# A change to a kernel

A Trainium2 kernel in raw Bass. Each change is traced through the code before it is run; then its result is given, and at the end why.

## The inputs

From the reference program:

~~~python
D_MODEL = 1024
BATCH = 1
SEQ = 512
DEPTH = 1
H_A = 8
DQK_A = D_MODEL // 16
DV_A = D_MODEL // 8
QK_A = H_A * DQK_A
V_A = H_A * DV_A
CHUNK = 64
CONV_K = 4
H_B = 8
HD_B = D_MODEL // 8
W_B = H_B * HD_B
QBLK = 128
D_FF = 4 * D_MODEL
EPS = 1e-6
IN_SIZES = (QK_A, QK_A, V_A, V_A, H_A, H_A, W_B, W_B, W_B, D_MODEL, D_MODEL)
IN_COLS = sum(IN_SIZES)
N_MIXERS = 2
RMS_EPS = 1e-6
GN_EPS = 1e-6
NEG_INF = -1e30
NSA_HEADS = 16
NSA_HEAD_DIM = 64
NSA_KV_GROUPS = 4
NSA_Q_PER_GROUP = NSA_HEADS // NSA_KV_GROUPS
NSA_WIDTH = NSA_HEADS * NSA_HEAD_DIM
NSA_KV_WIDTH = NSA_KV_GROUPS * NSA_HEAD_DIM
CMP_BLOCK = 32
CMP_STRIDE = 16
CMP_HIDDEN = 256
SLC_BLOCK = 64
SLC_TOPN = 16
SLC_Q_BLOCK = 32
WIN_SIZE = 512
WIN_Q_BLOCK = 128
FORCED_SCORE = 1e3
NSA_PROJ = NSA_WIDTH + 6 * NSA_KV_WIDTH + 3 * NSA_HEADS + 3 * NSA_WIDTH
REL_BUCKETS = 32
REL_MAX_DIST = 128
RET_HEADS = 4
RET_QK_DIM = 256
RET_V_DIM = 512
RET_QK_WIDTH = RET_HEADS * RET_QK_DIM
RET_CHUNK = 128
def setup_inputs(seed=0):
    out = dict(first_inputs(seed))
    for name, value in second_inputs(seed + 1).items():
        if name != "x":
            out[name + "_2"] = value
    return out
def setup_inputs(seed=0):
    import zlib
    import numpy as np
    out = dict(_drawn_inputs(seed))
    spreads = {}
    factors = {'b_gate': 8.0, 'sb_q_norm_g': 3.121, 'sb_k_norm_g': 2.911, 'nsa_cmp_k_pos_2': 2.681}
    for name, (base, spread) in spreads.items():
        noise = np.random.default_rng([zlib.crc32(name.encode()), seed]).standard_normal(out[name].shape)
        drawn = base * np.exp(spread * noise) if base else spread * noise
        out[name] = __import__('jax').numpy.asarray(drawn.astype(out[name].dtype))
    for name, factor in factors.items():
        out[name] = (out[name] * factor).astype(out[name].dtype)
    return out
~~~

## The kernel

This version passes the check below. Parts that the changes do not touch are left out, as marked.

~~~python
from contextlib import ExitStack
import numpy as np
import concourse.bass as bass
from concourse import mybir
ALU = mybir.AluOpType
ACT = mybir.ActivationFunctionType
AX_X = mybir.AxisListType.X
F32 = mybir.dt.float32
F32R = mybir.dt.float32r
P = 128
S = 512
D = 1024
TB = S // P
KT = D // P
SLAB = 256
WIDE = 512
HALF_K = KT // 2
# ... lines 18 to 20 left out
EPS = 1e-6
HA = 8
# ... lines 23 to 26 left out
HN = 16
# ... lines 28 to 33 left out
BUCKETS = 32
NEG = -1e30
QA, KA, VA, OA, IF = 0, 512, 1024, 2048, 3072
QB, KB, VB, GA, GB = 3088, 4112, 5136, 6160, 7184
NQ, NKC, NVC, NKS, NVS, NKW, NVW, NG, NZ = 0, 1024, 1280, 1536, 1792, 2048, 2304, 2560, 2608
CAUSAL_AT = (0, 512, 1024, 896)
CAUSAL_W = (512, 384, 256, 128)
# ... lines 41 to 44 left out
V_MIX, V_MLP, V_PRE, V_MNORM, V_CONV, V_BGATE, V_POSK, V_POSV, V_QN, V_KN, V_ROWS = (
    0, 8, 16, 24, 32, 64, 80, 96, 112, 113, 114)
C_ID, C_TRI, C_NEG, C_MIN, C_STRIP, C_VALID, C_ALL = 0, 128, 256, 384, 512, 592, 596
REV = S + P
COPIES = 16
OH_REV, OH_W = 1024, 1024 + REV
VEC_PARTS = (("mix_g", (V_MIX, 8)), ("mlp_g", (V_MLP, 8)), ("pre_g", (V_PRE, 8)),
             ("mnorm_g", (V_MNORM, 8)), ("conv_w", (V_CONV, 32)), ("b_gate", (V_BGATE, 16)),
             ("pos_k", (V_POSK, 16)), ("pos_v", (V_POSV, 16)), ("qn_g", (V_QN, 1)), ("kn_g", (V_KN, 1)))
SYNC_VECS = 5
# ... lines 55 to 74 left out
class Order:
    def __init__(self, eng, sem):
        self.eng, self.sem, self.n, self.shift = eng, sem, 0, 0
    def link(self, ins):
        ins.then_inc(self.sem, 1)
        self.n += 1
        self.eng.wait_ge(self.sem, self.n + self.shift)
def program(nc, a, out):
    with ExitStack() as ctx:
        def sem(name):
            return ctx.enter_context(nc.semaphore(name))
        base = -(-nc.sbuf_base // 64) * 64
        top = [base]
        def sb(name, shape, dt=F32, at=None):
            size = int(np.prod(shape[1:])) * 4
            if at is None:
                at = top[0]
                top[0] += -(-size // 32) * 32
                assert top[0] <= nc.sbuf_usable_end, (name, top[0])
            return nc.alloc_sbuf_tensor_at(name, shape, dt, offset=at)
        x_sb = sb("x_sb", [P, TB, D])
        act_hi = sb("act_hi", [P, KT, S], F32R)
        act_lo = sb("act_lo", [P, KT, S], F32R)
        w_raw = [sb(f"w_raw{i}", [P, KT, SLAB]) for i in range(2)]
        w_hi = [sb(f"w_hi{i}", [P, KT, SLAB], F32R) for i in range(2)]
        w_lo = [sb(f"w_lo{i}", [P, KT, SLAB], F32R) for i in range(2)]
        arena = top[0]
        K16 = 16384
# ... lines 103 to 108 stand in the diff
        q_b = sb("q_b", [P, HB, S], at=arena + 3 * K16)
        k_b = sb("k_b", [P, HB, S], at=arena + 4 * K16)
        v_b = sb("v_b", [P, TB, D], at=arena + K16)
        y_hi = sb("y_hi", [P, KT, S], F32R, at=arena + 3 * K16)
        y_lo = sb("y_lo", [P, KT, S], F32R, at=arena + 4 * K16)
# ... lines 114 to 165 left out
        vec_rows = sb("vec_rows", [V_ROWS, P])
        vec = sb("vec", [P, V_ROWS])
        bif = sb("bif", [32 + HA, 1])
        ones_row = sb("ones_row", [HA, S], at=arena + 3 * K16)
        u_col = sb("u_col", [P, TB, HA])
        ssq = sb("ssq", [P, 4, TB])
        rstd = sb("rstd", [P, 4, TB])
# ... lines 173 to 180 left out
        table = sb("table", [BUCKETS + 1, HN])
# ... lines 182 to 185 left out
        onehot = sb("onehot", [BUCKETS + 1, OH_W], at=t1 + 4096)
        bias_rev_sb = sb("bias_rev_sb", [HN, 640], at=t1 + 4096 + 4 * OH_W)
        bias_fwd_sb = sb("bias_fwd_sb", [P, 8, HN], at=t1 + 4096 + 4 * OH_W + 2560)
# ... lines 189 to 200 left out
        ps_g = ctx.enter_context(nc.psum_tensor("ps_g", [P, 2, 512], F32))
        ps_z = ctx.enter_context(nc.psum_tensor("ps_z", [P, 1536], F32))
        ps_t = ctx.enter_context(nc.psum_tensor("ps_t", [P, 1536], F32))
        ident = cst[:, C_ID:C_ID + P]
        def col(v, k):
            return vec[:, v + k:v + k + 1]
        def row_picker(i, rows_):
# ... lines 208 to 213 stand in the diff
        raw_landed = [sem(f"raw_landed{i}") for i in range(2)]
        hi_done = sem("hi_done")
        lo_done = sem("lo_done")
        tile_ready = sem("tile_ready")
        half_done = sem("half_done")
# ... lines 219 to 224 left out
        vec_t = sem("vec_t")
        vec_ready = sem("vec_ready")
        sq_done = sem("sq_done")
        var_ready = sem("var_ready")
        std_ready = sem("std_ready")
        xn_ready = sem("xn_ready")
        norm_done = sem("norm_done")
        norm_hi = sem("norm_hi")
        norm_lo = sem("norm_lo")
# ... lines 234 to 282 left out
        nsa_in = sem("nsa_in")
        oh_mm = sem("oh_mm")
        oh_cp = sem("oh_cp")
# ... lines 286 to 319 left out
        W, NW = a["w_in"], a["nsa_w_in"]
        slabs = []
        def add(kind, mat, col0, n, row0=0, w=SLAB):
            first = len(slabs)
# ... lines 324 to 338 stand in the diff
        N_GA = add("ga", W, GA, 4)
        N_GB = add("gb", W, GB, 4)
        N_WO = add_wide("wo", a["w_out"], 0, 2)
        N_MLP = len(slabs)
        for quarter in range(4):
            add("up", a["w_up"], quarter * D, 4)
            for p in range(PRODUCTS):
                slabs.append((None, quarter, 0, WIDE, "down", p, None))
        N_NQ = add("nq", NW, NQ, 4)
# ... lines 348 to 357 left out
        N_ZW = add_wide("zw", NW, NZ + 8 * SLAB, 2)
        N_NO = add_wide("no", a["nsa_w_out"], 0, 2)
        N_ALL = len(slabs)
        MLP_SLABS = 4 + PRODUCTS
        SB_CUT = 4
# ... lines 363 to 369 stand in the diff
            return slabs[n][3] // P if slabs[n][4] in FEATURE else TB
        def k_half(n):
            return slabs[n][6]
        def take(kind, bank=None):
            if bank is None:
                bank = (taken[0] + taken[1]) % 2
# ... lines 376 to 400 left out
        tile_of[N_ALL] = len(kinds)
# ... lines 402 to 413 left out
        for kind in kinds:
# ... lines 415 to 427 left out
        def end_tile(n):
            return tile_of[n] + tiles_of(n)
        def bank(t):
            g = bank_of[t]
            return ps_g[:, g, :] if g < 2 else ps_z[:, (g - 2) * 512:(g - 1) * 512]
        def free(t):
            return tile_free[bank_of[t]]
        def wait_tile_free(eng, t):
            eng.wait_ge(free(t), turn_of[t] + 1)
# ... lines 437 to 460 left out
        def slab_view(buf, n):
            if k_half(n) is None and slabs[n][4] != "down":
                return buf[:, :, 0:slabs[n][3]]
            return buf[:].rearrange("p k n -> p (k n)").rearrange("p (k n) -> p k n", n=WIDE)
        def split_hi(act, n):
            if n >= N_ALL:
                return
            b = n % 2
            wait_raw(act, n)
            if n >= 2:
                wait_slab_used(act, n - 2)
            nc.scalar.activation(slab_view(w_hi[b], n), slab_view(raw(n), n), ACT.Copy).then_inc(hi_done, 1)
        def split_lo(dve, n):
            if n >= N_ALL:
                return
            b = n % 2
            dve.wait_ge(hi_done, n + 1)
            nc.vector.tensor_tensor(slab_view(w_lo[b], n), slab_view(raw(n), n),
                                    slab_view(w_hi[b], n).bitcast(F32), ALU.subtract).then_inc(lo_done, 1)
# ... lines 480 to 501 left out
        def mm_half(pe, n, i, first_tile=None, hi=act_hi, lo=act_lo, activation_ready=None):
            t, b, k0 = tile_of[n] + i, n % 2, k_half(n) * HALF_K
            pe.wait_ge(lo_done, n + 1)
            if k_half(n) == 0:
                wait_bank(pe, t)
            m = slice(i * P, (i + 1) * P)
            wh, wl = slab_view(w_hi[b], n), slab_view(w_lo[b], n)
            for k in range(k0, k0 + HALF_K):
                if activation_ready is not None and i == 0:
                    activation_ready(k)
                if first_tile is not None and i == 0:
                    wait_tile_free(pe, first_tile + k)
                for j, (act, w) in enumerate(((hi, wh), (hi, wl), (lo, wh))):
                    mm = nc.tensor.matmul(bank(t), act[:, k, m], w[:, k - k0, :], start=(k == 0 and j == 0),
                                          stop=(k == KT - 1 and j == 2))
            if k_half(n) == 1:
                mm.then_inc(tile_ready, 1)
            elif i == TB - 1:
                mm.then_inc(half_done, 1)
        def mm_slab(pe, n, first_tile=None, hi=act_hi, lo=act_lo, activation_ready=None):
            for i in range(tiles_of(n)):
                if k_half(n) is None:
                    mm_tile(pe, n, i, hi, lo, activation_ready=activation_ready)
                else:
                    mm_half(pe, n, i, first_tile, hi, lo, activation_ready=activation_ready)
# ... lines 527 to 531 left out
        def feature_tiles(pe, n, src, block_ready, between=None, before=None, late=None):
            t0 = norm_tile_of[n]
            def turn(b, ks):
                for k in ks:
                    mm = nc.tensor.transpose(feature_bank(n, k)[:, b * P:(b + 1) * P],
                                             src(b)[:, k * P:(k + 1) * P], ident)
                    if b == TB - 1:
                        mm.then_inc(tile_ready if k < 2 else norm_done, 1)
            for j in range(TB - 1):
                block_ready(j)
                if j == 0 and before is not None:
                    wait_tile_free(pe, tile_of[before])
                    wait_tile_free(pe, tile_of[before] + 1)
                if late is None:
                    turn(j, range(2, KT))
                elif j == 0:
                    turn(j, (2, 3, 5, 6))
                else:
                    if j == 1:
                        turn(j, (2, 3, 5, 6))
                        late()
                        turn(0, (4, 7))
                    turn(j, (4, 7) if j == 1 else range(2, KT))
            if between is not None:
                between()
            for k in (0, 1):
                wait_bank(pe, t0 + k)
                for j in range(TB - 1):
                    turn(j, (k,))
            block_ready(TB - 1)
            turn(TB - 1, range(KT))
# ... lines 563 to 569 stand in the diff
        def tile_done(eng, t):
            eng.wait_ge(tile_ready, t + 1)
        def after_act(eng, t, k):
            eng.wait_ge(ev_act, act_count[t] + k)
        def after_dve(eng, t, k):
            eng.wait_ge(ev_dve, dve_count[t] + k)
        def act_feature_tile(act, n, k, which, gain):
# ... lines 577 to 583 stand in the diff
        def dve_feature_tile(dve, n, k, which, gain):
            t = norm_tile_of[n] + k
# ... lines 586 to 592 stand in the diff
            else:
                ins = nc.vector.scalar_tensor_tensor(act_lo[:, k, :], src, col(gain, k), hi, ALU.mult,
                                                     ALU.subtract)
            ins.then_inc(free(t) if k < 2 else norm_lo, 1)
        def act_evacuate(act, n, i):
            kind, s = slabs[n][4], slabs[n][5]
            t = tile_of[n] + i
# ... lines 600 to 609 left out
            if kind in ("va", "vb"):
                dst = v_a if kind == "va" else v_b
                nc.scalar.copy(dst[:, i, cols], bank(t)[:, 0:slabs[n][3]]).then_inc(done, 1)
            elif kind == "qb":
                dst = q_b[:, f, :] if f < HB else k_b[:, f - HB, :]
                nc.scalar.copy(dst, ps_g[:, g, :]).then_inc(done, 1)
# ... lines 616 to 619 left out
            elif kind == "gb":
# ... lines 621 to 623 left out
                nc.scalar.copy(y_hi[:, f, :], ev_t[:, g, :]).then_inc(ev_act, 1)
# ... lines 625 to 652 left out
            elif kind == "no":
                after_act(act, t, -1)
                nc.scalar.activation(ev_t[:, g, :], bank(t), ACT.Square,
                                     accum_out=ssq_y[:, i, s:s + 1]).then_inc(ev_act, 1)
# ... lines 657 to 665 left out
        def dve_evacuate(dve, order, n, i):
# ... lines 667 to 672 left out
            if kind == "conv":
# ... lines 674 to 678 left out
                for back in (1, 2, 3):
                    w = col(V_CONV, 8 * (3 - back) + f)
                    ins = nc.vector.scalar_tensor_tensor(y[:, back:S], ps[:, 0:S - back], w,
# ... lines 682 to 715 left out
            elif kind == "nz":
# ... lines 717 to 720 left out
                if branch == 0:
                    nc.vector.tensor_tensor(o_a[:, i, c], o_a[:, i, c], e, ALU.mult).then_inc(done, 1)
# ... lines 723 to 740 left out
        def dve_slab(dve, order, n):
# ... lines 742 to 746 left out
            for i in range(tiles_of(n)):
                dve_evacuate(dve, order, n, i)
                if i == 0 and token_major:
                    split_lo(dve, n + 1)
        def act_slab(act, n):
            split_hi(act, n + 1)
# ... lines 753 to 759 stand in the diff
            for p, (j0, j1) in enumerate(NORM_PARTS[which], parts_before(which)):
                for j in range(j0, j1):
                    block_there(j)
                    ins = nc.scalar.activation(xn[j][:], x_sb[:, j, :], ACT.Square,
                                               accum_out=ssq[:, which, j:j + 1])
                ins.then_inc(sq_done, 1)
                act.wait_ge(var_ready, p + 1)
                nc.scalar.activation(rstd[:, which, j0:j1], ssq[:, which, j0:j1],
                                     ACT.Sqrt).then_inc(std_ready, 1)
        def dve_rms(dve, order, which):
            parts, first = NORM_PARTS[which], parts_before(which)
            def mean_square(p):
                if p < len(parts):
                    dve.wait_ge(sq_done, first + p + 1)
                    v = ssq[:, which, parts[p][0]:parts[p][1]]
                    nc.vector.tensor_scalar(v, v, 1.0 / D, EPS, ALU.mult, ALU.add).then_inc(var_ready, 1)
            mean_square(0)
            for p, (j0, j1) in enumerate(parts):
                dve.wait_ge(std_ready, first + p + 1)
                r = rstd[:, which, j0:j1]
                order.link(nc.vector.reciprocal(r, r))
                for j in range(j0, j1):
                    nc.vector.tensor_scalar(xn[j][:], x_sb[:, j, :], rstd[:, which, j:j + 1], None,
# ... lines 783 to 788 stand in the diff
            return prod_count(q, p, i)
        def down_operand(p):
            if p == M6:
                return mix2_parts
            j = 0 if p in (M1, M5, M3) else 1
            half = slice(0, HALF_S) if p in (M1, M2, M3, M7) else slice(HALF_S, S)
# ... lines 795 to 809 left out
        def _(sp):
            def load_slab(n):
                mat, row0, col0, w, _, _, kh = slabs[n]
                b = raw_of[n]
                if raw_before[n] is not None:
                    sp.wait_ge(lo_done, raw_before[n] + 1)
                if kh is not None:
                    src = mat[row0:row0 + HALF_K * P, col0:col0 + w].rearrange("(k p) n -> p k n", p=P)
                    sp.dma_start(slab_view(w_raw[b], n), src).then_inc(raw_landed[b], 16)
                    return
                parts = ((0, 0, 32), (32, HA, w - 32)) if n == N_IF else ((0, 0, w),)
                for at, skip, m in parts:
                    src = mat[row0:row0 + D, col0 + skip:col0 + skip + m]
# ... lines 823 to 835 stand in the diff
                if q == 0:
                    sp.wait_ge(tile_ready, tile_of[N_MLP] - 2)
                else:
                    last_split = {0: M6, 1: M4, 2: M5, 3: M3}[i]
                    sp.wait_ge(lo_done, N_MLP + MLP_SLABS * (q - 1) + 4 + last_split + 1)
                    if i == 0:
                        sp.wait_ge(mixed_w, 4 * q)
                src = down_rows[:, q, i % 2, :, WIDE * (i // 2):WIDE * (i // 2 + 1)]
                sp.dma_start(down_raw[i][:], src).then_inc(down_in[i], 16)
# ... lines 845 to 860 left out
            for n in range(N_NQ, N_ALL):
                if n == N_KC:
                    wait_tile_free(sp, tile_of[N_NQ] - 1)
# ... lines 864 to 869 left out
                if n == N_NO:
                    sp.wait_ge(s_pv, 32)
                    sp.dma_start(gain_bc[:], a["post_gain"].partition_broadcast(P)).then_inc(gain_in, 16)
                load_slab(n)
            out_rows = out.rearrange("(b p) n -> p b n", p=P)
            for b in range(TB):
                sp.wait_ge(out_ready, b + 1)
                sp.dma_start(out_rows[:, b, :], xo[:, b, :]).then_inc(out_done, 16)
            sp.wait_ge(out_done, 16 * TB)
        @block.tensor
        def _(pe):
# ... lines 881 to 914 stand in the diff
                return nc.tensor.matmul(ps_t[at:at + HB, 1024:1536], row_picker(f // 2, HB), ev_t[:, f % 2, :],
                                        start=(f < 2), stop=(f >= 14), skip_group_check=True)
            for h in range(HA):
# ... lines 918 to 925 stand in the diff
                for b in range(TB):
                    at, w = CAUSAL_AT[b], CAUSAL_W[b]
                    for j, q in enumerate((a_q_hi, a_q_lo)):
                        mm = nc.tensor.matmul(ps_z[:, at:at + w], a_keys[:, b * P:(b + 1) * P],
                                              q[:, b * P:S], start=(j == 0), stop=(j == 1))
                mm.then_inc(a_scores, 1)
# ... lines 932 to 939 stand in the diff
                    at, w = CAUSAL_AT[b], CAUSAL_W[b]
                    mm = nc.tensor.matmul(ps_t[:, 512 + b * P:1024], v_a[:, b, h * P:(h + 1) * P],
                                          decay[:, at:at + w], start=(b == 0), stop=(b == TB - 1))
                nc.tensor.matmul(ps_t[0:HA, 1024:1024 + P], row_picker(h, HA), decay[:, 0:P],
# ... lines 944 to 961 left out
            def sb_values(h):
# ... lines 963 to 965 left out
                if h == 0:
                    wait_tile_free(pe, end_tile(N_VB + 3) - 2)
                    wait_tile_free(pe, end_tile(N_VB + 3) - 1)
# ... lines 969 to 1017 left out
            def down_product(q, p):
# ... lines 1019 to 1022 left out
                wh, wl = slab_view(w_hi[n % 2], n), slab_view(w_lo[n % 2], n)
# ... lines 1024 to 1221 left out
            for i in (1, 2, 3):
                mm_half(pe, N_ZW, i)
            for n in range(N_ZW + 1, N_NO):
                mm_slab(pe, n)
            feature_tiles(pe, N_NO, lambda b: o_a[:, b, :],
                          lambda b: wait_tile_free(pe, tile_of[N_NO - 1] + b), before=N_NO - 1)
            for n in range(N_NO, N_NO + 4):
                mm_slab(pe, n, activation_ready=features_ready(pe, n, 3) if n == N_NO else None)
# ... lines 1230 to 1241 stand in the diff
                    act.wait_ge(ev_act, act_count[end_tile(N_QA + 3)])
                else:
                    act.wait_ge(a_scores, h)
                nc.scalar.copy(a_keys[half:half + 64, :], qk_a[half:half + 64, 4 + ft, :])
# ... lines 1246 to 1266 stand in the diff
                if f >= 2:
                    act.wait_ge(a_ssq, f // 2 + f % 2)
                src = q_b[:, f, :] if f < HB else k_b[:, f - HB, :]
                wait_tile_free(act, tile_of[N_QB] + f)
                nc.scalar.activation(ev_t[:, f % 2, :], src, ACT.Square).then_inc(b_sq, 1)
            for h in range(HA):
                n = N_QB + h
# ... lines 1274 to 1292 left out
                nc.scalar.activation(num_sq[:], ps_t[:, 512:1024], ACT.Square).then_inc(a_num, 1)
# ... lines 1294 to 1296 left out
            nc.scalar.activation(rows[2][:], ps_t[0:HA, 1024:1536], ACT.Abs).then_inc(den_abs, 1)
# ... lines 1298 to 1418 left out
            def exps(u):
                act.wait_ge(s_max, u + 1)
                for b in range(TB):
                    p = probs[u % 2][:, ROWS_AT[b]:ROWS_AT[b] + ROWS_W[b]]
                    ins = nc.scalar.activation(p, p, ACT.Exp, bias=rneg[:, u % 2, b:b + 1],
                                               accum_out=rsum[:, u % 2, b:b + 1])
# ... lines 1425 to 1452 left out
            for u in range(32):
# ... lines 1454 to 1456 left out
                nc.scalar.copy(probs_t[:, 0:512], ps_t[:, 0:512]).then_inc(s_ta, 1)
# ... lines 1458 to 1475 left out
            for n in range(N_NO, N_ALL):
                split_hi(act, n + 1)
                for i in range(0 if k_half(n) == 0 else tiles_of(n)):
                    act_evacuate(act, n, i)
                    if n == N_ALL - 1:
                        act.wait_ge(var_ready, parts_before(3) + i + 1)
                        r = rstd[:, 3, i:i + 1]
                        nc.scalar.activation(r, r, ACT.Sqrt).then_inc(std_ready, 1)
# ... lines 1484 to 1502 stand in the diff
                dve.wait_ge(a_qk_hi, h + 1)
                nc.vector.tensor_tensor(a_keys[other, :], qk_a[own, 4 + ft, :],
                                        a_keys[own, :].bitcast(F32), ALU.subtract)
                for to in (own, other):
# ... lines 1507 to 1522 stand in the diff
                    order.link(nc.vector.tensor_tensor(rows[1][:], rows[1][:], rows[0][:], ALU.subtract))
                    order.link(nc.vector.tensor_tensor_scan(rows[2][:], ones_row[:], rows[1][:], 0.0,
                                                            ALU.mult, ALU.add))
                    nc.vector.tensor_tensor(rows[3][:], rows[3][:], rows[2][:], ALU.subtract)\
                        .then_inc(u_ready, 1)
                    dve.wait_ge(u_ready, 1)
                    order.link(nc.vector.tensor_tensor_scan(rows[0][:], rows[3][:], rows[3][:], 0.0,
# ... lines 1530 to 1538 stand in the diff
            for h in range(HA):
                split_lo(dve, N_QB + h + 1)
                dve.wait_ge(a_scores, h + 1)
                dve.wait_ge(a_masked, h + 1)
                nc.vector.scalar_tensor_tensor(decay[:], ps_z[:, 0:CAUSAL], DQK ** -0.5, decay[:], ALU.mult,
                                               ALU.mult).then_inc(a_probs, 1)
                if h < HA - 1:
                    a_lo(h + 1)
            def normalize(h):
                for e, (t, gain) in enumerate(((q_b, gq_s[:]), (k_b, col(V_KN, 0)))):
                    i = bc_load(h, e)
                    dve.wait_ge(bc_in[i % 8], 16 * (i // 8 + 1))
                    nc.vector.scalar_tensor_tensor(t[:, h, :], t[:, h, :], gain, bc[i % 8][:], ALU.mult,
                                                   ALU.mult).then_inc(b_normed, 1)
# ... lines 1553 to 1561 left out
            nc.vector.scalar_tensor_tensor(stats[32:32 + HA, :], ps_t[32:32 + HA, 1024:1536], 1.0 / P,
                                           den_sq[32:32 + HA, :], ALU.mult, ALU.add).then_inc(stat_sums, 1)
            dve.wait_ge(stat_roots, 1)
            nc.vector.reciprocal(stats[:], stats[:]).then_inc(stats_done, 1)
# ... lines 1566 to 1569 left out
            for h in range(HB):
# ... lines 1571 to 1582 left out
                for b in range(TB):
                    zd = ps_z[:, CAUSAL_AT[b]:CAUSAL_AT[b] + P]
                    ins = nc.vector.tensor_tensor(zd, zd, cst[:, C_MIN:C_MIN + P], ALU.min)
# ... lines 1586 to 1701 left out
            def cmp_logits(b):
# ... lines 1703 to 1708 left out
                for gg in range(2):
                    at = 512 * (b % 2) + 4 * gg * 2 * CPAD
                    ins = nc.vector.tensor_tensor(
# ... lines 1712 to 1748 left out
            for b in range(TB):
# ... lines 1750 to 1757 left out
                for e, ps in enumerate(cmp_outputs(b)):
                    ins = nc.vector.tensor_tensor(
# ... lines 1760 to 1763 left out
            for u in range(32):
# ... lines 1765 to 1779 left out
                for c, back in ((0, 1), (1, -1)):
# ... lines 1781 to 1785 left out
                    ins = nc.vector.tensor_tensor(
# ... lines 1787 to 1797 left out
            for b in range(TB):
# ... lines 1799 to 1801 left out
                nc.vector.tensor_scalar(r, r, 1.0 / D, EPS, ALU.mult, ALU.add).then_inc(var_ready, 1)
                dve.wait_ge(std_ready, parts_before(3) + b + 1)
                order.link(nc.vector.reciprocal(r, r))
                wait_tile_free(dve, tile_of[N_ALL - 1] + b)
                nc.vector.scalar_tensor_tensor(xo[:, b, :], y2[:, b, :], r, x_sb[:, b, :],
                                               ALU.mult, ALU.add).then_inc(out_ready, 1)
        @block.gpsimd
        def _(pool):
# ... lines 1810 to 1816 left out
            for name, (r0, k) in VEC_PARTS[SYNC_VECS:]:
                pool.dma_start(vec_rows[r0:r0 + k, :], a[name]).then_inc(vec_in_pool, 16)
            for c in range(2):
                pool.dma_start(bif[32 * c:32 * c + HA, :], a["b_if"][HA * c:HA * (c + 1), :])\
# ... lines 1821 to 1826 stand in the diff
            pool.dma_start(a["bias_fwd"].rearrange("(c p) h -> p c h", p=P), bias_fwd_sb[:])\
                .then_inc(bias_out, 16)
            def load_m(h):
                pool.dma_start(m_bc[h % 2][:], a["m_rows"][h].partition_broadcast(P)).then_inc(m_in[h % 2], 16)
            pool.wait_ge(const_in, 16)
# ... lines 1832 to 1839 left out
            for h in range(HA):
# ... lines 1841 to 1847 left out
                s0, s1, s2, s3 = (decay[:, CAUSAL_AT[b]:CAUSAL_AT[b] + CAUSAL_W[b]] for b in range(TB))
# ... lines 1849 to 1913 left out
            def key_lo(c):
# ... lines 1915 to 1917 left out
                for to in (0, 64):
                    ins = nc.gpsimd.tensor_tensor(k_lo[c % 2][to:to + 64, :], keys[half:half + 64, g // 2, :],
# ... lines 1920 to 1937 left out
DRAM = dict(
# ... lines 1939 to 1942 left out
    mix_g=("norm_mix_g", (8, P)), mlp_g=("norm_mlp_g", (8, P)), pre_g=("pre_norm_gain_2", (8, P)),
# ... lines 1944 to 1948 left out
def build(nc, inputs):
# ... lines 1950 to 1957 left out
    table = np.asarray(inputs["rel_bias_table_2"])
# ... lines 1959 to 1973 left out
~~~

## The check

Each version is built for the chip and then run in the instruction-level simulator with its race detector on. The run must end, and the outputs must be finite and agree with the reference within bounds. A version can fail by a data race, a semaphore race, a deadlock, NaN or inf, wrong values, a read of memory that it has not written, or a refusal by the build. The simulator fills memory that was never written with NaN and refuses most reads of bytes that still belong to an earlier tile.

## Change 1, to the kernel above

~~~diff
--- before.py
+++ after.py
@@ -103,6 +103,7 @@
         top[0] += 6 * K16
         xn = [sb(f"xn{b}", [P, D], at=arena + 2 * K16 + 4096 * b if b < 3
                  else arena + 5 * K16) for b in range(TB)]
+        gain_row = sb("gain_row", [1, D], at=arena + 4 * K16)
         qk_a = sb("qk_a", [P, 8, S], at=arena)
         v_a = sb("v_a", [P, TB, D], at=arena + K16)
         y_f = sb("y_f", [P, 8, S], at=arena + 2 * K16)
@@ -208,6 +209,15 @@
             at = C_STRIP + 39 - i
             return cst[:, at:at + rows_]
         const_in = sem("const_in")
+        gain_row_in = sem("gain_row_in")
+        ones_set = sem("ones_set")
+        gain_spread = sem("gain_spread")
+        first_w_in = sem("first_w_in")
+        first_w_hi = sem("first_w_hi")
+        first_w_lo = sem("first_w_lo")
+        first_t = sem("first_t")
+        first_hi = sem("first_hi")
+        first_lo = sem("first_lo")
         x_in = [sem(f"x_in{b}") for b in range(TB)]
         vec_in = sem("vec_in")
         vec_in_pool = sem("vec_in_pool")
@@ -324,15 +334,16 @@
             for i in range(n):
                 slabs.append((mat, row0, col0 + i * w, w, kind, i, None))
             return first
-        def add_wide(kind, mat, col0, n, row0=0):
+        def add_wide(kind, mat, col0, n, row0=0, s0=0):
             first = len(slabs)
-            for i in range(n):
+            for i in range(s0, s0 + n):
                 for half in range(2):
                     slabs.append((mat, row0 + half * HALF_K * P, col0 + i * WIDE, WIDE, kind, i, half))
             return first
+        N_VA = add_wide("va", W, VA, 1)
+        N_IF = add("if", W, IF, 1, w=P)
         N_QA = add("conv", W, QA, 4)
-        N_IF = add("if", W, IF, 1, w=P)
-        N_VA = add_wide("va", W, VA, 2)
+        N_VA2 = add_wide("va", W, VA, 1, s0=1)
         N_QB = add("qb", W, QB, 8)
         N_VB = add_wide("vb", W, VB, 2)
         N_OA = add("oa", W, OA, 4)
@@ -363,7 +374,7 @@
         FEATURE = {"conv", "if", "ng", "qb", "oa", "ga", "gb", "up", "nq", "nkc", "nvc", "nks", "nkw"}
         BY_ACT = {"norm": 1, "conv": 1, "no": 1, "oa": 1, "ga": 1, "gb": 2, "up": 3, "nz": 1, "zw": 1}
         BY_DVE = {"gb": 1}
-        norm_before = {N_QA, N_MLP, N_NQ, N_NO}
+        norm_before = {N_MLP, N_NQ, N_NO}
         tile_of, norm_tile_of, half_of, kinds = {}, {}, {}, []
         bank_of, turn_of, taken = [], [], [0] * 4
         def tiles_of(n):
@@ -563,7 +574,7 @@
         def features_ready(pe, n, which):
             def wait(k):
                 if k >= 2:
-                    pe.wait_ge(norm_lo, 6 * which + k - 1)
+                    pe.wait_ge(norm_lo, 6 * (which - 1) + k - 1)
                 elif k == 1:
                     wait_tile_free(pe, norm_tile_of[n] + 1)
             return wait
@@ -577,7 +588,7 @@
             if k < 2:
                 tile_done(act, norm_tile_of[n] + k)
             else:
-                act.wait_ge(norm_done, 6 * which + k - 1)
+                act.wait_ge(norm_done, 6 * (which - 1) + k - 1)
             scale = 1.0 if gain is None else col(gain, k)
             nc.scalar.activation(act_hi[:, k, :], feature_bank(n, k), ACT.Copy,
                                  scale=scale).then_inc(ev_act if k < 2 else norm_hi, 1)
@@ -586,7 +597,7 @@
             if k < 2:
                 after_act(dve, t, 1)
             else:
-                dve.wait_ge(norm_hi, 6 * which + k - 1)
+                dve.wait_ge(norm_hi, 6 * (which - 1) + k - 1)
             src, hi = feature_bank(n, k), act_hi[:, k, :].bitcast(F32)
             if gain is None:
                 ins = nc.vector.tensor_tensor(act_lo[:, k, :], src, hi, ALU.subtract)
@@ -753,7 +764,7 @@
             if k_half(n) != 0:
                 for i in range(tiles_of(n)):
                     act_evacuate(act, n, i)
-        NORM_PARTS = (((0, 1), (1, 3), (3, 4)), ((0, 3), (3, 4)), ((0, 3), (3, 4)))
+        NORM_PARTS = (((0, 1), (1, 2), (2, 3), (3, 4)), ((0, 3), (3, 4)), ((0, 3), (3, 4)))
         def parts_before(which):
             return sum(len(parts) for parts in NORM_PARTS[:which])
         def act_rms(act, which, block_there):
@@ -783,6 +794,13 @@
                                             ALU.mult).then_inc(xn_ready, 1)
                     if j == (j0 if which else j1 - 1):
                         mean_square(p + 1)
+        FIRST_BANKS = ((ps_z[:, 1024:1536], ps_t[:, 0:512]), (ps_t[:, 512:1024], ps_t[:, 1024:1536]))
+        def first_bank(b, j):
+            return FIRST_BANKS[j][b % 2]
+        def first_blocks(t, b, j):
+            return t[:, 4 * j:4 * j + 4, b * P:(b + 1) * P]
+        def first_pieces(buf, e):
+            return slab_view(buf, N_VA)[:, 2 * e:2 * e + 2, :]
         def prod_count(q, p, i):
             return 2 * (PRODUCTS * q + p) + i + 1
         def added(q, p, i):
@@ -823,13 +841,17 @@
                     sp.dma_start(w_raw[b][:, :, at:at + m], src.rearrange("(k p) n -> p k n", p=P))\
                         .then_inc(raw_landed[b], 16)
             x_rows = a["x"].rearrange("(b p) n -> p b n", p=P)
-            for b in range(TB):
+            sp.dma_start(x_sb[:, 0, :], x_rows[:, 0, :]).then_inc(x_in[0], 16)
+            first_rows = W[0:HALF_K * P, VA:VA + WIDE].rearrange("(k p) n -> p k n", p=P)
+            sp.dma_start(first_pieces(w_raw[0], 0), first_rows[:, 0:2, :]).then_inc(first_w_in, 16)
+            sp.dma_start(first_pieces(w_raw[0], 1), first_rows[:, 2:4, :]).then_inc(raw_landed[0], 16)
+            for b in range(1, TB):
                 sp.dma_start(x_sb[:, b, :], x_rows[:, b, :]).then_inc(x_in[b], 16)
-            for name, (r0, k) in VEC_PARTS[:SYNC_VECS]:
-                sp.dma_start(vec_rows[r0:r0 + k, :], a[name]).then_inc(vec_in, 16)
-            for n in range(N_MLP):
-                if n == 1:
-                    sp.wait_ge(raw_landed[0], 16)
+            for n in range(1, N_MLP):
+                if n == 2:
+                    sp.wait_ge(first_w_lo, 1)
+                    for name, (r0, k) in VEC_PARTS[:SYNC_VECS]:
+                        sp.dma_start(vec_rows[r0:r0 + k, :], a[name]).then_inc(vec_in, 16)
                 load_slab(n)
             down_rows = a["w_down"].rearrange("(q h k p) n -> p q h k n", h=2, k=HALF_K, p=P)
             def load_down(q, i):
@@ -881,34 +903,70 @@
             def turn_vectors():
                 pe.wait_ge(vec_in, 16 * SYNC_VECS)
                 pe.wait_ge(vec_in_pool, 16 * (len(VEC_PARTS) - SYNC_VECS + 2))
-                nc.tensor.transpose(ps_g[:, 0, 0:V_ROWS], vec_rows[:], ident[0:V_ROWS, 0:V_ROWS])\
+                nc.tensor.transpose(ps_t[:, 1280:1280 + V_ROWS], vec_rows[:], ident[0:V_ROWS, 0:V_ROWS])\
                     .then_inc(vec_t, 1)
-                pe.wait_ge(vec_ready, 1)
-            feature_tiles(pe, N_QA, lambda b: xn[b], lambda b: pe.wait_ge(xn_ready, b + 1), turn_vectors)
+            def bias_rows():
+                pe.wait_ge(nsa_in, 32)
+                nc.tensor.matmul(ps_t[0:HN, 512:1024], table[:], onehot[:, OH_REV:OH_REV + 512],
+                                 start=True, stop=True)
+                nc.tensor.matmul(ps_t[0:HN, 1024:1152], table[:],
+                                 onehot[:, OH_REV + 512:OH_REV + 640], start=True, stop=True)
+                for c in range(8):
+                    mm = nc.tensor.matmul(ps_t[:, 1152 + HN * c:1152 + HN * (c + 1)],
+                                          onehot[:, c * P:(c + 1) * P], table[:], start=True,
+                                          stop=True)
+                mm.then_inc(oh_mm, 1)
+            def first_turns(b):
+                pe.wait_ge(xn_ready, b + 1)
+                for j in range(2):
+                    if b >= 2:
+                        pe.wait_ge(first_lo, 2 * (b - 2) + j + 1)
+                    for k in range(4):
+                        mm = nc.tensor.transpose(first_bank(b, j)[:, k * P:(k + 1) * P],
+                                                 xn[b][:, (4 * j + k) * P:(4 * j + k + 1) * P], ident)
+                    mm.then_inc(first_t, 1)
+            pe.wait_ge(gain_row_in, 16)
+            pe.wait_ge(ones_set, 1)
+            for c in range(2):
+                mm = nc.tensor.matmul(ps_g[:, c, :], ones_row[0:1, 0:P], gain_row[:, c * 512:(c + 1) * 512],
+                                      start=True, stop=True)
+            mm.then_inc(gain_spread, 1)
+            pe.wait_ge(const_in, 16)
+            first_turns(0)
+            pe.wait_ge(first_w_lo, 1)
+            wh, wl = slab_view(w_hi[0], N_VA), slab_view(w_lo[0], N_VA)
+            for b in range(TB):
+                t, m = tile_of[N_VA] + b, slice(b * P, (b + 1) * P)
+                if b == 2:
+                    pe.wait_ge(xn_ready, TB)
+                pe.wait_ge(first_hi, 2 * b + 1)
+                for k in range(HALF_K):
+                    if k == 2:
+                        pe.wait_ge(lo_done, 1)
+                    nc.tensor.matmul(bank(t), act_hi[:, k, m], wh[:, k, :], start=(k == 0), stop=False)
+                    nc.tensor.matmul(bank(t), act_hi[:, k, m], wl[:, k, :], start=False, stop=False)
+                    if k == 0:
+                        pe.wait_ge(first_lo, 2 * b + 1)
+                    mm = nc.tensor.matmul(bank(t), act_lo[:, k, m], wh[:, k, :], start=False, stop=False)
+                    if k == 2 and b < TB - 1:
+                        first_turns(b + 1)
+            mm.then_inc(half_done, 1)
+            for b in range(TB):
+                pe.wait_ge(first_lo, 2 * b + 2)
+                mm_half(pe, N_VA + 1, b)
+            turn_vectors()
+            bias_rows()
+            mm_slab(pe, N_IF)
             for n in range(N_QA, N_QA + 4):
-                mm_slab(pe, n, activation_ready=features_ready(pe, n, 0) if n == N_QA else None)
-                if n == N_QA:
-                    pe.wait_ge(nsa_in, 32)
-                    nc.tensor.matmul(ps_t[0:HN, 512:1024], table[:], onehot[:, OH_REV:OH_REV + 512],
-                                     start=True, stop=True)
-                    nc.tensor.matmul(ps_t[0:HN, 1024:1152], table[:],
-                                     onehot[:, OH_REV + 512:OH_REV + 640], start=True, stop=True)
-                    for c in range(8):
-                        mm = nc.tensor.matmul(ps_t[:, 1152 + HN * c:1152 + HN * (c + 1)],
-                                              onehot[:, c * P:(c + 1) * P], table[:], start=True,
-                                              stop=True)
-                    mm.then_inc(oh_mm, 1)
-            mm_slab(pe, N_IF)
-            mm_slab(pe, N_VA)
-            mm_slab(pe, N_VA + 1)
-            mm_slab(pe, N_VA + 2)
+                mm_slab(pe, n)
+            mm_slab(pe, N_VA2)
             pe.wait_ge(u_ready, 1)
             pe.wait_ge(oh_cp, 2)
             for b in range(TB):
                 mm = nc.tensor.transpose(ps_t[:, 1024 + b * HA:1024 + (b + 1) * HA],
                                          rows[3][:, b * P:(b + 1) * P], ident[0:HA, 0:HA])
             mm.then_inc(u_t, 1)
-            mm_slab(pe, N_VA + 3)
+            mm_slab(pe, N_VA2 + 1)
             def row_square(pe, f):
                 pe.wait_ge(b_sq, f + 1)
                 at = 64 + 32 * (f % 2)
@@ -918,8 +976,8 @@
                 n = N_QB + h
                 if h == 0:
                     pe.wait_ge(u_col_ready, 1)
-                    wait_tile_free(pe, tile_of[N_VA + 3])
-                    wait_tile_free(pe, tile_of[N_VA + 3] + 1)
+                    wait_tile_free(pe, tile_of[N_VA2 + 1])
+                    wait_tile_free(pe, tile_of[N_VA2 + 1] + 1)
                 else:
                     pe.wait_ge(a_probs, h)
                 pe.wait_ge(a_qk, h + 1)
@@ -932,8 +990,8 @@
                 mm_tile(pe, n, 0)
                 pe.wait_ge(a_probs, h + 1)
                 if h == 0:
-                    wait_tile_free(pe, end_tile(N_VA + 3) - 2)
-                    wait_tile_free(pe, end_tile(N_VA + 3) - 1)
+                    wait_tile_free(pe, end_tile(N_VA2 + 1) - 2)
+                    wait_tile_free(pe, end_tile(N_VA2 + 1) - 1)
                 else:
                     pe.wait_ge(a_num, h)
                 for b in range(TB):
@@ -1230,12 +1288,43 @@
         @block.scalar
         def _(act):
             order = Order(act, act_order)
+            act.dma_start(gain_row[:], a["mix_g"].rearrange("(o a) b -> o (a b)", o=1)).then_inc(gain_row_in, 16)
             act.dma_start(cst[:], a["cst"]).then_inc(const_in, 16)
-            act_rms(act, 0, lambda b: act.wait_ge(x_in[b], 16))
-            split_hi(act, 0)
+            act.wait_ge(ones_set, 1)
+            order.link(nc.scalar.activation(ssq[0:1, 0, 0:1], ones_row[0:1, 0:1], ACT.Sqrt))
+            def first_squares(b):
+                act.wait_ge(x_in[b], 16)
+                nc.scalar.activation(xn[b][:], x_sb[:, b, :], ACT.Square,
+                                     accum_out=ssq[:, 0, b:b + 1]).then_inc(sq_done, 1)
+            def first_root(b):
+                act.wait_ge(var_ready, b + 1)
+                nc.scalar.activation(rstd[:, 0, b:b + 1], ssq[:, 0, b:b + 1], ACT.Sqrt).then_inc(std_ready, 1)
+            def first_high(b, j):
+                act.wait_ge(first_t, 2 * b + j + 1)
+                nc.scalar.copy(first_blocks(act_hi, b, j), first_bank(b, j).rearrange("p (k t) -> p k t", t=P))\
+                    .then_inc(first_hi, 1)
+            first_squares(0)
+            first_root(0)
+            act.wait_ge(first_w_in, 16)
+            nc.scalar.copy(first_pieces(w_hi[0], 0), first_pieces(w_raw[0], 0)).then_inc(first_w_hi, 1)
+            act.wait_ge(raw_landed[0], 16)
+            nc.scalar.copy(first_pieces(w_hi[0], 1), first_pieces(w_raw[0], 1)).then_inc(hi_done, 1)
+            first_high(0, 0)
+            first_squares(1)
+            first_root(1)
+            first_high(0, 1)
+            first_squares(2)
+            first_root(2)
+            first_high(1, 0)
+            first_squares(3)
+            first_root(3)
+            first_high(1, 1)
+            first_high(2, 0)
+            split_hi(act, 1)
+            first_high(2, 1)
+            first_high(3, 0)
+            first_high(3, 1)
             act.wait_ge(vec_ready, 1)
-            for k in range(KT):
-                act_feature_tile(act, N_QA, k, 0, V_MIX)
             def a_hi(h):
                 half, ft = 64 * (h % 2), h // 2
                 if h == 0:
@@ -1246,21 +1335,21 @@
                 for to in (0, 64):
                     ins = nc.scalar.copy(a_q_hi[to:to + 64, :], qk_a[half:half + 64, ft, :])
                 ins.then_inc(a_qk_hi, 1)
-            for n in range(N_QA, N_QB):
-                if n != N_IF:
+            for n in range(N_VA, N_QB):
+                if n not in (N_VA, N_IF):
                     split_hi(act, n + 1)
-                if n == N_VA:
+                if n == N_QA:
                     wait_tile_free(act, tile_of[N_IF])
                     order.link(nc.scalar.activation(rows[0][:], rows[2][:], ACT.Abs))
                     order.link(nc.scalar.activation(rows[0][:], rows[0][:], ACT.Exp, scale=-1.0))
                     nc.scalar.activation(rows[0][:], rows[0][:], ACT.Ln, bias=1.0).then_inc(gate_act, 1)
                 for i in range(0 if k_half(n) == 0 else tiles_of(n)):
-                    if n == N_IF - 1 and i == 1:
+                    if n == N_IF - 1 and i == TB - 1:
                         split_hi(act, N_IF + 1)
                     act_evacuate(act, n, i)
-                if n == N_VA + 1:
+                if n == N_VA2:
                     a_hi(0)
-                if n == N_VA + 2:
+                if n == N_QA + 1:
                     act.wait_ge(gate_dve, 1)
                     nc.scalar.activation(rows[1][:], rows[1][:], ACT.Exp, scale=-1.0).then_inc(gate_act, 1)
             def square(f):
@@ -1484,19 +1573,56 @@
         @block.vector
         def _(dve):
             order = Order(dve, dve_order)
-            order.link(nc.vector.memset(ones_row[:], 1.0))
-            dve.wait_ge(const_in, 16)
-            dve_rms(dve, order, 0)
+            nc.vector.memset(ones_row[:], 1.0).then_inc(ones_set, 1)
+            def first_mean(b):
+                dve.wait_ge(sq_done, b + 1)
+                v = ssq[:, 0, b:b + 1]
+                nc.vector.tensor_scalar(v, v, 1.0 / D, EPS, ALU.mult, ALU.add).then_inc(var_ready, 1)
+            def first_normed(b):
+                dve.wait_ge(std_ready, b + 1)
+                r = rstd[:, 0, b:b + 1]
+                order.link(nc.vector.reciprocal(r, r))
+                if b == 0:
+                    dve.wait_ge(gain_spread, 1)
+                nc.vector.scalar_tensor_tensor(xn[b][:], x_sb[:, b, :], r, ps_g[:].rearrange("p a n -> p (a n)"),
+                                               ALU.mult, ALU.mult).then_inc(xn_ready, 1)
+            def first_low(b, j):
+                dve.wait_ge(first_hi, 2 * b + j + 1)
+                nc.vector.tensor_tensor(first_blocks(act_lo, b, j),
+                                        first_bank(b, j).rearrange("p (k t) -> p k t", t=P),
+                                        first_blocks(act_hi, b, j).bitcast(F32), ALU.subtract).then_inc(first_lo, 1)
+            first_mean(0)
+            first_normed(0)
+            dve.wait_ge(first_w_hi, 1)
+            nc.vector.tensor_tensor(first_pieces(w_lo[0], 0), first_pieces(w_raw[0], 0),
+                                    first_pieces(w_hi[0], 0).bitcast(F32), ALU.subtract).then_inc(first_w_lo, 1)
+            first_low(0, 0)
+            first_mean(1)
+            first_normed(1)
+            first_low(0, 1)
+            first_mean(2)
+            first_low(1, 0)
+            first_normed(2)
+            first_mean(3)
+            first_low(1, 1)
+            first_normed(3)
+            first_low(2, 0)
+            first_low(2, 1)
+            first_low(3, 0)
+            dve.wait_ge(lo_done, 1)
+            split_lo(dve, 1)
+            first_low(3, 1)
             dve.wait_ge(vec_t, 1)
-            nc.vector.tensor_copy(vec[:], ps_g[:, 0, 0:V_ROWS]).then_inc(vec_ready, 1)
+            nc.vector.tensor_copy(vec[:], ps_t[:, 1280:1280 + V_ROWS]).then_inc(vec_ready, 1)
             dve.wait_ge(vec_ready, 1)
             order.link(nc.vector.tensor_scalar(gq_s[:], col(V_QN, 0), HD ** -0.5, None, ALU.mult))
             order.link(nc.vector.memset(k_diag[:], 0.0))
             nc.vector.tensor_scalar(mn_q[:], vec[:, V_MNORM:V_MNORM + HA], 0.25, None, ALU.mult)
             order.link(nc.vector.tensor_scalar(half_bg[:], vec[:, V_BGATE:V_BGATE + HA], 0.5, None, ALU.mult))
-            split_lo(dve, 0)
-            for k in range(KT):
-                dve_feature_tile(dve, N_QA, k, 0, V_MIX)
+            dve.wait_ge(oh_mm, 1)
+            nc.vector.tensor_copy(bias_rev_sb[:], ps_t[0:HN, 512:1152]).then_inc(oh_cp, 1)
+            nc.vector.tensor_copy(bias_fwd_sb[:], ps_t[:, 1152:1152 + 8 * HN]
+                                  .rearrange("p (c h) -> p c h", h=HN)).then_inc(oh_cp, 1)
             def a_lo(h):
                 half, ft = 64 * (h % 2), h // 2
                 own, other = slice(half, half + 64), slice(64 - half, 128 - half)
@@ -1507,16 +1633,11 @@
                     ins = nc.vector.tensor_tensor(a_q_lo[to, :], qk_a[own, ft, :],
                                                   a_q_hi[own, :].bitcast(F32), ALU.subtract)
                 ins.then_inc(a_qk, 1)
-            for n in range(N_QA, N_QB):
+            for n in range(N_VA + 1, N_QB):
                 split_lo(dve, n + 1)
                 for i in range(0 if k_half(n) == 0 else tiles_of(n)):
                     dve_evacuate(dve, order, n, i)
                 if n == N_QA:
-                    dve.wait_ge(oh_mm, 1)
-                    nc.vector.tensor_copy(bias_rev_sb[:], ps_t[0:HN, 512:1152]).then_inc(oh_cp, 1)
-                    nc.vector.tensor_copy(bias_fwd_sb[:], ps_t[:, 1152:1152 + 8 * HN]
-                                          .rearrange("p (c h) -> p c h", h=HN)).then_inc(oh_cp, 1)
-                if n == N_VA:
                     wait_tile_free(dve, tile_of[N_IF])
                     dve.wait_ge(gate_act, 1)
                     order.link(nc.vector.tensor_scalar(rows[1][:], rows[2][:], 0.0, None, ALU.min))
@@ -1530,9 +1651,8 @@
                                                             ALU.max, ALU.max))
                     nc.vector.tensor_tensor(rows[1][:], rows[2][:], rows[0][:], ALU.add).then_inc(gate_dve, 1)
                     nc.vector.tensor_scalar(rows[0][:], rows[0][:], -1.0, None, ALU.mult).then_inc(gate_dve, 1)
-                if n == N_VA + 1:
+                if n == N_VA2:
                     a_lo(0)
-                if n == N_VA + 2:
                     dve.wait_ge(u_t, 1)
                     nc.vector.tensor_copy(u_col[:], ps_t[:, 1024:1024 + TB * HA]
                                           .rearrange("p (b h) -> p b h", h=HA)).then_inc(u_col_ready, 1)
@@ -1821,6 +1941,9 @@
                     .then_inc(vec_in_pool, 16)
             pool.dma_start(table[:], a["table"]).then_inc(nsa_in, 16)
             pool.dma_start(onehot[:], a["onehot"]).then_inc(nsa_in, 16)
+            pool.wait_ge(hi_done, 1)
+            nc.gpsimd.tensor_tensor(first_pieces(w_lo[0], 1), first_pieces(w_raw[0], 1),
+                                    first_pieces(w_hi[0], 1).bitcast(F32), ALU.subtract).then_inc(lo_done, 1)
             pool.wait_ge(oh_cp, 2)
             pool.dma_start(a["bias_rev"], bias_rev_sb[:].unsqueeze(1).broadcast_to([HN, COPIES, REV]))\
                 .then_inc(bias_out, 16)
~~~

### Trace

1. The diff, hunk by hunk.
 - `gain_row`: partition 0, 4096 bytes at `arena + 4 * K16`.
 - Nine new semaphores.
 - Slab order becomes N_VA=0 (halves 0, 1), N_IF=2, N_QA=3..6, N_VA2=7, 8.
 - `norm_before` loses N_QA; the `norm_lo/norm_hi/norm_done` counts become `6 * (which - 1)`.
 - `NORM_PARTS[0]` has four parts.
 - `FIRST_BANKS`: ps_z bank 2, ps_t banks 0 to 2.
 - SP: slab 0 is loaded in two pieces, and the vector loads move later.
 - PE: gain broadcast into `ps_g`, per-block transposes, a hand-written first half slab; `turn_vectors` moves to `ps_t[:, 1280:1394]`; `bias_rows` follows it.
 - ACT, DVE: the matching sequences.
 - Pool: one subtract for `w_lo[0]`.

2. `gain_row` and `ones_row`. `act.dma_start(gain_row...)` raises `gain_row_in`; the memset raises `ones_set`; PE waits for both. xn[0..2] end at 2*K16+12288, `ones_row` sits at 3*K16, `gain_row` at 4*K16 and xn[3] at 5*K16, so these do not overlap. `k_b`, at the same address as `gain_row`, is written many slabs later. The ACT warm-up Sqrt into `ssq[0:1, 0, 0:1]` reads `ones_row` after `ones_set` and is linked before the first Square overwrites it.

3. Statistics counts. For b=0, 1, 2, 3: `sq_done` reaches b+1, then `var_ready` b+1, `std_ready` b+1, `xn_ready` b+1. Totals are four each, matching `parts_before(1)` = 4 and the four blocks. ACT's dump into `xn[b]` precedes DVE's overwrite through sq_done → var_ready → std_ready.

4. Could the first slab's tiles overwrite the gain in `ps_g`? The allocator is left out, but the head loop waits for tiles 0 and 1 of a wide slab before writing `ps_z[:, 0:...]`, which puts those in ps_z banks 0 and 1. Tiles 2 and 3 then fall in `ps_g`. The line `if b == 2: pe.wait_ge(xn_ready, TB)` holds PE until DVE has made its last gain read.

5. Transposes. `first_turns(b)` for b≥2 waits `first_lo` at 2(b-2)+j+1: b=2 waits for 1, 2; b=3 for 3, 4. DVE's low order is (0,0),(0,1),(1,0),(1,1),(2,0),(2,1),(3,0),(3,1), so the counts name the right readers, and each low follows its high. No first bank is ps_z 0 or 1 or ps_g, so the accumulations are separate.

6. Slab 0 pieces. `first_w_in` covers rows 0 and 1, `raw_landed[0]` rows 2 and 3. ACT makes both highs; DVE makes low piece 0 (`first_w_lo`); Pool makes piece 1 (`lo_done` 1). PE waits for `first_w_lo`, then `lo_done` at k=2. DVE waits `lo_done, 1` before `split_lo(1)`, so its second increment is ordered. SP reloads `w_raw[0]` for slab 2 only after `first_w_lo`, with `load_slab` waiting for slab 0's `lo_done`. Pool touches only SBUF, so its operands are in a memory that it may access.

7. Deadlock? PE at b=0, k=2 calls `first_turns(1)`, needing xn_ready 2. DVE reaches it after first_low(0,0), which needs first_hi 1, which needs first_t 1 only. At b=1, first_turns(2) needs xn_ready 3; DVE has first_low(1,0) before it, needing first_hi 3 from first_t 3, already issued. At b=2, xn_ready 4 needs first_low(1,1), first_hi 4 and first_t 4, all available. The last lows use first_t 8, issued at b=2. `mm_half(N_VA + 1, b)` needs lo_done 2: hi_done 2 comes after first_high(2,0). No cycle appears.

8. Later order. ACT at n=1 issues split_hi(2), and at i=3 split_hi(3), which requires slab 1's tiles to be complete. At N_QA the gate chain follows N_IF's evacuation, and `u_ready` is produced at n=3, before PE asks for it after N_VA2. At n=7 DVE has issued split_lo(8) before a_lo(0) and `u_t`. `add_wide(... s0=1)` gives columns 512 to 1023 and index 1, so v_a is filled in both halves.

9. The moved vector transpose. Removed: `pe.wait_ge(vec_ready, 1)` after the transpose. New destination: `ps_t[:, 1280:1280 + V_ROWS]`, columns 1280..1393, in ps_t's third 512-column bank (1024..1535). Prior use of that bank by `first_bank` closes because PE passed first_lo 8 in the b=3 trip.

10. What follows on PE? `bias_rows()` waits only `nsa_in, 32`, raised by Pool's DMAs. It then writes `ps_t[0:HN, 512:1024]` (second bank), next `ps_t[0:HN, 1024:1152]`, and for c=0..7 `ps_t[:, 1152+16c:1168+16c]`, ending at column 1280. The byte ranges miss 1280..1393, but the last nine matmuls are in the third bank. The c-loop writes all four quadrants.

11. The reader. DVE: `dve.wait_ge(vec_t, 1)` then `tensor_copy(vec[:], ps_t[:, 1280:1280 + V_ROWS])`, all 128 partitions of that bank. Is this read ordered against the nine matmuls? Its completion raises `vec_ready`, for which ACT and DVE wait but PE no longer does. `nsa_in` says nothing of DVE. PE's next wait tied to DVE progress comes in `mm_slab(N_IF)`, after `bias_rows`. In the other direction, DVE waits for `oh_mm` only after the copy. So neither order is imposed.

12. Does a disjoint address excuse it? The Trainium skill's PSUM page says that a TensorE write and a VectorE read on one bank and quadrant collide even at disjoint columns, and that PSUM must be guarded by bank and quadrant. The 512-column matmul in the second bank probably gives DVE time, but elapsed time is not a semaphore.

13. Other neighbours: the oh copies read banks 2 and 3 of ps_t after `oh_mm`, and `u_t` waits for `oh_cp` 2. DVE's dropped const_in wait is replaced by the chain through PE's `const_in` wait and its later increments.

14. Weighing: the numerics, counts and handoffs close. The one open pair is DVE's `vec` copy against the `bias_rows` matmuls in ps_t's third bank, unordered since the `vec_ready` wait left PE. It is a bank conflict rather than a byte overlap, so the remaining doubt is whether it is flagged when the timing separates the two. A data race is the forecast.

Verdict before the run: it fails with a data race (chance of passing: 37 in 100).

### Result

The version failed with a data race.

~~~text
PsumBankConflict: PSUM bank conflict (core 0): DVE READ(ps_t) and the earlier PE WRITE(ps_t) both use PSUM bank 7, partitions 0-31, and nothing orders them: the earlier instruction is PE instruction #133 and engine DVE is only synchronized with PE instructions through #131.
Prior Instruction I-575 :  PE Matmult out=[dt.float32@ps_t_set+1024:[[1536, 16], [1, 128]]] in=[dt.float32@onehot_166_set+1536:[[1664, 33], [1, 128]], dt.float32@table_161_set:[[16, 33], [1, 16]]] start_tensor_calc=True stop_tensor_calc=True tile_size=(64, 32) tile_position=(0, 0) 
Current Instruction I-10031 : DVE TensorCopy wait:S[vec_t]>=1 out=[dt.float32@vec_146_set:[[114, 128], [1, 114]]] in=[dt.float32@ps_t_set+1280:[[1536, 128], [1, 114]]]  update:S[vec_ready]++1
~~~

## Trying a fix

Steps 9 to 11 found this fault. PE #133, at `ps_t` offset 1024, is the 128-column `bias_rows` matmul; `vec_t` orders DVE's copy only through #131, the transpose. The nine bank 7 matmuls need `vec_ready` 1, which completes the copy; the bank 6 matmul can precede that wait.

~~~diff
--- before.py
+++ after.py
@@ -910,4 +910,5 @@
                 nc.tensor.matmul(ps_t[0:HN, 512:1024], table[:], onehot[:, OH_REV:OH_REV + 512],
                                  start=True, stop=True)
+                pe.wait_ge(vec_ready, 1)
                 nc.tensor.matmul(ps_t[0:HN, 1024:1152], table[:],
                                  onehot[:, OH_REV + 512:OH_REV + 640], start=True, stop=True)
~~~

All nine matmuls in bank 7 now follow DVE's read of it. DVE reaches that copy after `first_low(3, 1)` and `vec_t`, both fed by PE work issued before the new wait, and asks for `oh_mm` only afterwards, so no cycle arises. `vec_ready` stays at one increment. The copies behind `oh_mm` are guarded by `oh_cp` before `u_t`. What remains is a second fault in the reordered head that the first one hid; the printed handoffs show none, so a pass is likely. Chance of passing: 84 in 100.

The patched version passed the check.

The run confirms that one PE wait clears the reported pair and that no second fault showed; the patched version was not run on a chip. The wait cures the fault. It holds the nine matmuls in the bank that DVE's copy reads, and leaves the bank 6 matmul free. A wait directly after the transpose would also close it, but would hold that matmul too; that place was not run.

## Why change 1 failed

The deciding rule is in the message and on the Trainium skill's PSUM page: guard by bank and quadrant, not by address. Before the change the transpose went to `ps_g`, and `pe.wait_ge(vec_ready, 1)` right after it held PE's next writes. On that page an overlap raises `PSUM_COLLISION` and mostly corrupts the read, so a result on a chip could be wrong; whether the two overlap in time was not run.

The trace in hindsight. The forecast was right, by the right cause. Steps 9 to 11 decided it, and step 12 supplied the rule.

The result settles the doubt in steps 12 and 14: the checker asks for an ordering, so time given by the 512-column matmul does not count. The message also names the third-bank matmul as the earlier of the two instructions, so it does not bear out step 12's guess that the 512-column matmul "probably gives DVE time". Step 4 rested on an inferred allocation, and step 6's reload on the left-out `raw_of` and `raw_before`.

To carry over. When a change moves a PSUM scratch region or drops the wait after its reader, list PE's next writes by bank and quadrant, not by columns, up to PE's next wait that covers that read.
